# A change to a kernel

A Trainium2 kernel in raw Bass. Each change is traced through the code before it is run; then its result is given, and at the end why.

## The inputs

From the reference program:

~~~python
D_MODEL = 1024
BATCH = 1
SEQ = 256
DEPTH = 2
DEC_BATCH = 8
DEC_SEQ = 4
PAST_LEN = 2048
PAGE_SIZE = 128
MIX_WIDTH = D_MODEL
CONV_WIDTH = MIX_WIDTH // 2
CONV_K = 3
DN_HEADS = 4
DN_HEAD_DIM = (MIX_WIDTH - CONV_WIDTH) // DN_HEADS
DN_WIDTH = DN_HEADS * DN_HEAD_DIM
DN_CONV_K = 4
DN_CHUNK = 64
D_FF = 2816
N_EXPERTS = 8
TOP_K = 2
D_EXPERT = D_FF // 2
N_DENSE = (DEPTH + 1) // 2
N_MOE = DEPTH // 2
DEEPNORM_ALPHA = (2.0 * DEPTH) ** 0.25
DEEPNORM_BETA = (8.0 * DEPTH) ** -0.25
LN_EPS = 1e-5
RMS_EPS = 1e-6
OFF_CB = 0
OFF_CC = OFF_CB + CONV_WIDTH
OFF_CH = OFF_CC + CONV_WIDTH
OFF_QKV = OFF_CH + CONV_WIDTH
OFF_Z = OFF_QKV + 3 * DN_WIDTH
OFF_BETA = OFF_Z + DN_WIDTH
OFF_A = OFF_BETA + DN_HEADS
P_TOTAL = OFF_A + DN_HEADS
kernel_name = 'hymba_conv_gdn_deepnorm_adaln_step'
F32 = jnp.float32
_drawn_inputs = setup_inputs
def setup_inputs(seed: int = 0) -> dict:
    key = jax.random.key(seed)
    ks = jax.random.split(key, 32)
    nrm = jax.random.normal
    d = D_MODEL
    dt = jnp.exp(jax.random.uniform(ks[10], (DEPTH, DN_HEADS), F32, np.log(1e-3), np.log(1e-1)))
    return {
        'x_prompt': nrm(ks[0], (BATCH, SEQ, d), F32),
        'x_sample': nrm(ks[1], (DEC_BATCH, DEC_SEQ, d), F32),
        'state_conv': nrm(ks[2], (DEPTH, DEC_BATCH, CONV_K - 1, CONV_WIDTH), F32),
        'state_dn_conv': nrm(ks[3], (DEPTH, DEC_BATCH, DN_CONV_K - 1, 3 * DN_WIDTH), F32),
        'state_dn': 0.1 * nrm(ks[4], (DEPTH, DEC_BATCH, DN_HEADS, DN_HEAD_DIM, DN_HEAD_DIM), F32),
        'c_prompt': nrm(ks[5], (BATCH, d), F32),
        'c_sample': nrm(ks[6], (DEC_BATCH, d), F32),
        'w_in': nrm(ks[7], (DEPTH, d, P_TOTAL), F32) * d ** -0.5,
        'conv_w': nrm(ks[8], (DEPTH, CONV_K, CONV_WIDTH), F32) * CONV_K ** -0.5,
        'dn_conv_w': nrm(ks[9], (DEPTH, DN_CONV_K, 3 * DN_WIDTH), F32) * DN_CONV_K ** -0.5,
        'a_log': jnp.log(jax.random.uniform(ks[11], (DEPTH, DN_HEADS), F32, 1.0, 16.0)),
        'dt_bias': dt + jnp.log(-jnp.expm1(-dt)),
        'dn_norm_w': 1.0 + 0.02 * nrm(ks[12], (DEPTH, DN_HEAD_DIM), F32),
        'w_out': nrm(ks[13], (DEPTH, MIX_WIDTH, d), F32) * MIX_WIDTH ** -0.5 * DEEPNORM_BETA,
        'w_ada': nrm(ks[14], (DEPTH, d, 6 * d), F32) * d ** -0.5 * 0.2,
        'b_ada': 0.02 * nrm(ks[15], (DEPTH, 6 * d), F32),
        'ln_g': 1.0 + 0.02 * nrm(ks[16], (DEPTH, 2, d), F32),
        'ln_b': 0.02 * nrm(ks[17], (DEPTH, 2, d), F32),
        'w_ff_gate': nrm(ks[18], (N_DENSE, d, D_FF), F32) * d ** -0.5,
        'w_ff_up': nrm(ks[19], (N_DENSE, d, D_FF), F32) * d ** -0.5,
        'w_ff_down': nrm(ks[20], (N_DENSE, D_FF, d), F32) * D_FF ** -0.5 * DEEPNORM_BETA,
        'w_router': nrm(ks[21], (N_MOE, d, N_EXPERTS), F32) * d ** -0.5,
        'b_router': 0.01 * nrm(ks[22], (N_MOE, N_EXPERTS), F32),
        'w_exp_gate': nrm(ks[23], (N_MOE, N_EXPERTS, d, D_EXPERT), F32) * d ** -0.5,
        'w_exp_up': nrm(ks[24], (N_MOE, N_EXPERTS, d, D_EXPERT), F32) * d ** -0.5,
        'w_exp_down': nrm(ks[25], (N_MOE, N_EXPERTS, D_EXPERT, d), F32) * D_EXPERT ** -0.5 * DEEPNORM_BETA,
    }
def setup_inputs(seed=0):
    import zlib
    import numpy as np
    out = dict(_drawn_inputs(seed))
    spreads = {}
    factors = {'dn_norm_w': 7.359, 'b_router': 4.078}
    for name, (base, spread) in spreads.items():
        noise = np.random.default_rng([zlib.crc32(name.encode()), seed]).standard_normal(out[name].shape)
        drawn = base * np.exp(spread * noise) if base else spread * noise
        out[name] = jnp.asarray(drawn.astype(out[name].dtype))
    for name, factor in factors.items():
        out[name] = (out[name] * factor).astype(out[name].dtype)
    return out
~~~

## The kernel

This version passes the check below. Parts that the changes do not touch are left out, as marked.

~~~python
from contextlib import ExitStack
import concourse.bass as bass
from concourse import mybir
F32 = mybir.dt.float32
F32R = mybir.dt.float32r
ALU = mybir.AluOpType
ACT = mybir.ActivationFunctionType
AX_X = mybir.AxisListType.X
P = 128
D = 1024
KT = D // P
NP_ = 256
NSEQ = 8
NT = 4
NS = NSEQ * NT
N = NP_ + NS
DEPTH = 2
CW = 512
CT = CW // P
H = 4
QT = 3 * H
CK, DK = 3, 4
CE = NP_ + CK - 1 + NSEQ * (NT + CK - 1)
DE = NP_ + DK - 1 + NSEQ * (NT + DK - 1)
DS0 = NP_ + DK - 1
CS0 = NP_ + CK - 1
PTOT = 3592
FF = 2816
FT = FF // P
NE = 8
DX = FF // 2
XT = DX // P
QTR = KT // 2
ALPHA = (2.0 * DEPTH) ** 0.25
LN_EPS = 1e-5
RMS_EPS = 1e-6
NU = 9
DEC = 8
C1U = [1, 3, 5, 7, 8]
BLK = 2048
RAW = 6
SPLIT = 2
W_IN = [('k', 8), ('k', 9), ('q', 6), ('q', 7), ('v', 10), ('v', 11),
        ('z', 12), ('z', 13), ('c', 2), ('h', 4), ('c', 3), ('h', 5), ('b', 0), ('b', 1)]
ADA_CB = 6 * D // 512
LEVELS = [2, 4, 8, 16, 32, 64]
W_HI = [0, 1, 2, 4, 5, 6, 7, 3]
W_LOW = [0, 1, 4, 5, 6, 7, 2, 3]
GRP = {'A': (2, 3, [0, 1, 2, 3]), 'B': (6, 7, [4, 5, 6, 7])}
UNIT = 32
MOVING = 2 * N // UNIT - 1
NSLOT = (NE + MOVING) * UNIT
TT = 96
NTT = N // TT
SETS = 7
PER = P // UNIT
assert NE + MOVING == PER * (SETS - 1) + 1
WIDTH = [512, 512, 384]
RING = 3
XS = [(kind, c, k) for c in range(len(WIDTH)) for kind in ('gate', 'up') for k in range(KT)]
XS += [('down', h, k) for h in range(2) for k in range(XT)]
NX = len(XS)
# ... lines 63 to 72 stand in the diff
    return [j for j in range(MOVING) if j not in act_copies(s) + pool_copies(s)]
def width(s):
    return WIDTH[XS[s][1]] if XS[s][0] != 'down' else 512
def set_of(j):
    return NE // PER + j // PER
def order(s):
    return [0, 1, 6, 2, 3, 4, 5] if s == NX - 1 else list(range(SETS))
def set_done(s, t):
# ... lines 81 to 95 stand in the diff
EARLY = 3
ACT_UG = [0, 1, 2, 3, 4, 6, 8, 10, 12, 14]
DVE_UG = [5, 7, 9, 11, 13, 15]
WIDE = (512, 512, P)
ROUTER_PE = ("logits_made", "logits_turned", "placed")
ROUTER_DVE = ("logits_shifted", "sel_made")
FIRST3 = (7, 0)
def paired(l, c):
    return (l, c // 4) == (0, 0)
def ada_ends(l, c):
    return c % 2 == 1 if paired(l, c) else c % 4 == 3
def steps_of():
    s = [('start',), ('params',)]
    ada = [(l, c) for l in range(DEPTH) for c in range(ADA_CB)]
    last = []
    def more_ada(n=1):
        for _ in range(n):
            if ada:
                a = ada.pop(0)
                if last:
                    s.append(('adaT', *last.pop()))
                s.append(('ada', *a))
                if ada_ends(*a):
                    last.append(a)
    def flush():
        if last:
            s.append(('adaT', *last.pop()))
    def tile(l, m, t):
        s.append(('pt', l, m, t))
    for l in range(DEPTH):
        if l == 0:
            more_ada(2)
            flush()
            s.append(('u', 0, -1))
            more_ada()
            s.append(('st_in', 0))
            more_ada()
            flush()
        fill = [(m, t) for m in range(6, 14) for t in range(2)]
        def filler(n=1):
            for _ in range(n):
                ahead = fill[1:2] if fill[0] < (8, 0) else fill[1:3] if fill[0] == (8, 0) else fill[2:3]
                s.extend(('ts', l, *x) for x in ahead if fill[0] >= FIRST3)
                tile(l, *fill.pop(0))
        def cv(g, h):
            s.append(('cv', l, g, h))
        def solve(k, lev):
            s.append((k, l, lev, 'A'))
            s.append((k, l, lev, 'B'))
            if lev == 2:
                s.append((k, l, lev, 'C'))
        def step(k, lev, half):
            s.append((k, l, lev, half))
        def one(*names):
# ... lines 150 to 346 left out
        elif s[0] in ('pt', 'wo') and s[3] == 0:
# ... lines 348 to 368 left out
NORM_DVE = ("sum", "sum_squares", "uab", "mean", "centre0", "centre1", "var", "centre2",
# ... lines 370 to 397 left out
LOADS = []
# ... lines 399 to 410 left out
def slot_freed(slot):
    kind, v = LOADS[max(x for x in range(len(LOADS)) if x % RAW == slot)]
    if kind == 'lo':
        return lo_of(v)
    return ("bank_full1", v) if kind == 'tile' else ("ada_used", v + 1)
# ... lines 416 to 427 left out
def program(nc, ins, outs, steps=None):
    steps = STEPS if steps is None else steps
    with ExitStack() as ctx:
# ... lines 431 to 433 left out
        def S(name):
            if name not in sems:
                sems[name] = ctx.enter_context(nc.semaphore(name))
            return sems[name]
# ... lines 438 to 595 left out
        SGX = nc.alloc_sbuf_tensor_at("SGX", [P, SETS - 1, 512], F32, offset=uh_at)
# ... lines 597 to 602 left out
        OH = at_m("OH", 2 * NTT * D, [TT, NTT, NSLOT + P - UNIT], F32R)
        HX = at_m("HX", 0, [P, XT * NSLOT])
        o = max(XT * NSLOT, 2 * NTT * D + NTT * (NSLOT + P - UNIT))
        CPU = at_m("CPU", o, [P, 512]); o += 512
        UG = at_m("UG", o, [P, KT, NSLOT])
        YH = at_m("YH", o, [P, SETS, 512], F32R)
        YL = at_m("YL", o + SETS * 512, [P, SETS, 512], F32R); o += 2 * SETS * 512
        assert KT * NSLOT <= 2 * SETS * 512
        ST = at_m("ST", o, [P, SETS, N], F32R); o += SETS * N
        GLB = at_m("GLB", o, [P, 2, D]); o += 2 * D
        ZT = at_m("ZT", o, [P, 512]); o += 512 + 224
        XAL = at_m("XAL", o, [P, 2, KT])
        BS = at_m("BS", o, [P, 3, 2, 6]); o += 40
        MV = at_m("MV", o, [P, 3, 2]); o += 8
        RS = at_m("RS", o, [P, 3]); o += 8
        GSL = at_m("GSL", o, [P, SETS]); o += 8
        OWN = at_m("OWN", o, [P, SETS]); o += 8
        MASK4 = at_m("MASK4", o, [P, PER]); o += 8
        M2 = at_m("M2", o, [TT, NTT, 3]); o += 16
        G3 = at_m("G3", o, [P, SETS, 3]); o += 24
        GQ = at_m("GQ", o, [P, SETS, 6 * NTT]); o += 6 * NTT * SETS + 2
        o = max(o, (221280 - mask_at) // 4)
        GLQ = at_m("GLQ", o, [P, 2, 2 * P])
        IOTA = at_m("IOTA", o, [TT, NSLOT]); o += NSLOT
        IDX = at_m("IDX", o, [P, NE]); o += NE
        PR = at_m("PR", o, [TT, NTT, NE]); o += NTT * NE
        EQ = at_m("EQ", o, [TT, NTT, NE]); o += NTT * NE
        SELP = at_m("SELP", o, [TT, 2 * NTT + 1, NE]); o += (2 * NTT + 1) * NE
        SEL = SELP[:, NTT:2 * NTT, :]
        SE = at_m("SE", o, [TT, 2, NTT, NE]); o += 2 * NTT * NE
        SLOT = at_m("SLOT", o, [TT, NTT, NE]); o += NTT * NE
        OVER = at_m("OVER", o, [TT, NTT, NE]); o += NTT * NE
        SAME = at_m("SAME", o, [P, UNIT])
        PICK = at_m("PICK", o, [TT, 2, NTT, NE]); o += 2 * NTT * NE
        S12 = at_m("S12", o, [TT, 2 * NTT]); o += 8
        G12 = at_m("G12", o, [TT, 2 * NTT]); o += 8
        RED = at_m("RED", o, [TT, 8]); o += 8
        FOURTH = at_m("FOURTH", o, [P, PER, UNIT])
        BEFORE = at_m("BEFORE", o, [TT, NE, NE]); o += NE * NE
        TMP8 = at_m("TMP8", o, [TT, NE, NE]); o += NE * NE
        UNITS = at_m("UNITS", o, [TT, NE]); o += NE
        AHEAD = at_m("AHEAD", o, [TT, NE]); o += NE
        ENDS = at_m("ENDS", o, [TT, NE]); o += NE
        SHIFT = at_m("SHIFT", o, [TT, NE]); o += NE
        FIRST = at_m("FIRST", o, [TT, NE]); o += NE
        BEYOND = at_m("BEYOND", o, [TT, NE]); o += NE
        TMPX = at_m("TMPX", o, [TT, MOVING, NE]); o += MOVING * NE
        XIDF = at_m("XIDF", o, [TT, MOVING]); o += MOVING + 7
        IDM = at_m("IDM", o, [TT, NTT, TT + 6], F32R); o += NTT * (TT + 6) + 6
        GSEQ = at_m("GSEQ", o, [P, KT, NS]); o += KT * NS
        XID = at_m("XID", o, [TT, MOVING], mybir.dt.int32); o += MOVING + 7
        block = ctx.enter_context(nc.Block())
        def weights(s, j):
            if j < NE:
                return XW[:, s % RING, j, 0:width(s)]
# ... lines 658 to 665 stand in the diff
        def x_loaded(engine, s, half):
            engine.wait_ge(S(f"x_full{(2 * s + half) % RAW}"), 16 * (s // RING + 1))
        def ug_read(engine, v):
            if v in ACT_UG:
                engine.wait_ge(S("ug_read_act"), ACT_UG.index(v) + 1)
            else:
                engine.wait_ge(S("ug_read_dve"), DVE_UG.index(v) + 1)
        def walk(fn):
            fills = [0] * 8
            for i, s in enumerate(steps):
                fn(s, i, list(fills))
                for b, n in banks_of(s).items():
                    fills[b] += n
        def w_src(s):
            l, m = s[1], s[2]
            if s[0] == 'pt':
                c = W_IN[m][1] * 256
                return ins['w_in'][l, :, c:c + 256].rearrange("(k p) n -> p k n", p=P)
            return ins['w_out'][l, :, m * 256:m * 256 + 256].rearrange("(k p) n -> p k n", p=P)
        @block.sync
        def _(sp):
            owner = []
            def freed_by(kind):
                k, v = kind
                if k == 'lo':
                    return lo_of(v)
                return ("bank_full1", v) if k == 'tile' else ("ada_used", v + 1)
            def load(dst_cols, src, kind):
                n = len(owner)
                if n >= RAW:
                    name, v = freed_by(owner[n - RAW])
                    sp.wait_ge(S(name), v)
                sp.dma_start(dst_cols, src).then_inc(S(f"raw_full{n % RAW}"), 16)
                owner.append(kind)
            def step(s, i, base):
                n, m, a = POS[i]
                k = s[0]
                l = s[1] if len(s) > 1 else 0
                if k == 'start':
                    for c in range(3):
                        rows = min(P, N - c * P)
                        src = ins['x_prompt'][0, c * P:(c + 1) * P, :] if c < 2 else \
                            ins['x_sample'].rearrange("s t d -> (s t) d")
                        sp.dma_start(XIN[0:rows, c, :], src).then_inc(S("x_loaded"), 16)
                    sp.dma_start(CIN[0:1, :], ins['c_prompt']).then_inc(S("c_loaded"), 16)
                    sp.dma_start(CIN[1:9, :], ins['c_sample']).then_inc(S("c_loaded"), 16)
                    sp.wait_ge(S("pin_cleared"), 1)
                    for dst, src in (
                            (PIN[0:96, 0, :], ins['b_ada'].rearrange("l (j p) -> (l j) p", p=P)),
                            (PIN[0:32, 1, :], ins['ln_g'].rearrange("l i (j p) -> (l i j) p", p=P)),
                            (PIN[32:64, 1, :], ins['ln_b'].rearrange("l i (j p) -> (l i j) p", p=P)),
                            (PIN[64:66, 1, :], ins['dn_norm_w']),
                            (PIN[96:120, 1, :], ins['conv_w'].rearrange("l k (j p) -> (l k j) p", p=P)),
                            (PIN[0:96, 2, :], ins['dn_conv_w'].rearrange("l k (j p) -> (l k j) p", p=P))):
                        sp.dma_start(dst, src).then_inc(S("p_loaded"), 16)
                    sp.dma_start(ROW[0:1, 0:8], ins['dt_bias'].rearrange("(o l) h -> o (l h)", o=1)).then_inc(S("p_loaded"), 16)
                    sp.dma_start(ROW[0:1, 8:16], ins['a_log'].rearrange("(o l) h -> o (l h)", o=1)).then_inc(S("p_loaded"), 16)
                    with nc.allow_non_contiguous_dma("eight columns of w_in"):
# ... lines 724 to 775 left out
                elif k == 'moe':
                    w_of = {'gate': ins['w_exp_gate'], 'up': ins['w_exp_up'], 'down': ins['w_exp_down']}
                    for s_, (kind, c, k_) in enumerate(XS):
                        for half in range(2):
# ... lines 780 to 788 left out
                            src = w_of[kind][0, PER * half:PER * half + PER, k_ * P:k_ * P + P, 512 * c:512 * c + width(s_)]
                            sp.dma_start(XW[:, s_ % RING, PER * half:PER * half + PER, 0:width(s_)],
# ... lines 791 to 794 left out
                        if s_ in (RING + 1, RING + 2):
                            src = ins[('ln_g', 'ln_b')[s_ - RING - 1]][l, 1:2, :].rearrange("o (h q j) -> q o h j", h=2, q=PER)
                            for q in range(PER):
                                sp.dma_start(GLQ[UNIT * q:UNIT * q + UNIT, s_ - RING - 1, :].rearrange("p (h j) -> p h j", h=2),
                                             src[q].broadcast_to([UNIT, 2, P])).then_inc(S("p_loaded"), 16)
                    sp.wait_ge(S("y_done"), 3)
                    dst = outs[1].rearrange("s t (h q j) -> q (s t) h j", h=2, q=PER)
                    for q in range(PER):
                        sp.dma_start(dst[q], ZO[UNIT * q:UNIT * q + UNIT, 2, 0:2 * P].rearrange("p (h j) -> p h j", h=2)).then_inc(
                            S("y2_stored"), 16)
                    sp.wait_ge(S("y2_stored"), 16 * PER)
            walk(step)
        @block.gpsimd
        def _(pool):
# ... lines 809 to 880 left out
            unit = {j: pool.value_load(XID[0:1, j:j + 1], min_val=0, max_val=NE - 1) for j in POOL_MORE}
# ... lines 882 to 891 left out
        def _(pe):
# ... lines 893 to 952 left out
            def step(s, i, base):
# ... lines 954 to 1155 left out
                elif k == 'X':
# ... lines 1157 to 1167 left out
                    else:
# ... lines 1169 to 1171 left out
                        for x, u in enumerate(us):
                            for to, up, down in corners(s[2]):
                                mm = pe.matmul(bank[GRP[s[3]][to]][down, x * s[2]:x * s[2] + s[2]], MT[up, u, down], Tm[up, u, up],
                                               start=True, stop=True)
                                if x == len(us) - 1:
                                    mm.then_inc(full[GRP[s[3]][to]], 1)
                elif k == 'Y' and s[2] >= 32:
                    us = GRP[s[3]][2]
                    for to in ((0, 1) if s[2] == 32 else (0,)):
                        pe.wait_ge(read[GRP[s[3]][to]], base[GRP[s[3]][to]])
                    for to in ((0, 1) if s[2] == 32 else (1,)):
                        fill(base, GRP[s[3]][to])
                    for x, u in enumerate(us):
                        v = slice(x * s[2], x * s[2] + s[2])
                        for to, up, down in corners(s[2]):
                            b = GRP[s[3]][to if s[2] == 32 else 1]
# ... lines 1188 to 1277 left out
                elif k == 'lnm':
# ... lines 1279 to 1283 left out
                    pe.wait_ge(S("norm_dve"), norm_count(NORM_DVE, which, "sum"))
# ... lines 1285 to 1350 left out
                elif k == 'moe':
# ... lines 1352 to 1425 left out
                        if c == 0:
                            for v in range(EARLY):
                                piece(v, 0, 1)
                    for c in range(1, NTT):
                        pe.wait_ge(S("utl_made"), c + 1)
                        for v in range(EARLY):
                            mm = piece(v, c, 1)
                            if c == NTT - 1:
                                mm.then_inc(S("ug_full"), 1)
                    for v in range(EARLY, NUG):
                        if v == EARLY + 1:
                            pe.wait_ge(S("uth_made"), 6)
                            pe.wait_ge(S("utl_made"), 6)
                        if v == KT:
                            pe.wait_ge(S("onehot_made"), NTT + 1)
                        if v >= KT:
                            ug_read(pe, v - KT)
                        for x in range(2):
                            for c in range(NTT):
                                mm = piece(v, c, x)
                        mm.then_inc(S("ug_full"), 1)
                    def set_waits(s_, t):
                        kind, c, k_ = XS[s_]
                        if t < NE // PER:
                            x_loaded(pe, s_, t)
                        else:
                            pe.wait_ge(S("act_copied"), copied(act_copies, s_, t))
                            pe.wait_ge(S("dve_copied"), copied(dve_copies, s_, t))
                            pe.wait_ge(S("pool_copied"), copied(pool_copies, s_, t))
                        if s_ == 0:
                            ug_read(pe, KT + UG_BANK.index(t))
                        if k_ == 0 and kind == 'up':
                            pe.wait_ge(S("gate_read"), SETS * c + t + 1)
                        elif s_ > 0 and k_ == 0 and kind == 'gate':
                            pe.wait_ge(S("up_read"), SETS * (c - 1) + t + 1)
                        elif k_ == 0 and c == 0 and kind == 'down':
                            pe.wait_ge(S("up_read"), SETS * 2 + t + 1)
                            pe.wait_ge(S("h_turned"), turned(1, SETS - 1))
                        elif k_ == 0 and kind == 'down':
                            pe.wait_ge(S("yl_made"), t + 1)
                        if s_ == DOWN0 + KT and t == 0:
                            pe.wait_ge(S("h_turned"), turned(2, SETS - 1))
                    def unit_set(s_, t):
                        kind, c, k_ = XS[s_]
                        set_waits(s_, t)
                        units = range(PER * t, PER * t + PER if t < SETS - 1 else PER * t + 1)
                        if kind == 'down':
                            for q in range(PER):
                                if t < SETS - 1:
                                    u = PER * t + q
                                    to, w_ = bank[t][UNIT * q:UNIT * q + UNIT, :], weights(s_, u)
                                else:
                                    u = PER * t
                                    to, w_ = bank[t][UNIT * q:UNIT * q + UNIT, 0:P], weights(s_, u)[:, q * P:q * P + P]
# ... lines 1480 to 1486 stand in the diff
                                first = groups * x % PER
                                at_ = groups * x // PER * n_
                                for q in range(groups):
                                    g_ = first + q
# ... lines 1491 to 1497 stand in the diff
                            pe.wait_ge(S("share_made"), 1)
                        else:
                            pe.wait_ge(S("share_read"), t)
                        for c in range(NTT):
                            mm = pe.matmul(bank[7][:, c * (TT + 6):c * (TT + 6) + TT + 6], OH[:, c, t * P:t * P + P], IDM[:, c, :],
                                           start=True, stop=True)
                        return mm
                    def turn_x(c, h):
                        for j in range(4):
                            if c < 2:
                                mm = pe.transpose(bank[7][:, j * P:j * P + P], xT[:, 4 * h + j, c * P:c * P + P], ident[:, :])
                            else:
                                mm = pe.matmul(bank[7][NS * j:NS * j + NS, 0:P], xT[:, 4 * h + j, NP_:N], ident[:, :], start=True, stop=True)
                        return mm
                    def scatter(b, c, t, ts):
                        for y, of in enumerate((YH, YL)):
                            for q in range(1 if c < 2 else PER):
                                to, st, w_ = (bank[b][:, :], ST[:, t, c * P:c * P + P], of[:, t, :]) if c < 2 else \
                                    (bank[b][NS * q:NS * q + NS, 0:P], ST[:, t, NP_:N].bitcast(F32),
                                     of[:, t, q * P:q * P + P].bitcast(F32))
                                mm = pe.matmul(to, st, w_, start=(t == ts[0] and y == 0), stop=(t == ts[-1] and y == 1))
                        return mm
                    def out(c):
                        pe.wait_ge(S("yl_made"), SETS)
                        for t in range(SETS):
                            mm = scatter(7, c, t, range(SETS))
                        return mm
                    for s_ in range(NX):
                        for t in order(s_):
                            unit_set(s_, t)
                            if (s_, t) in AT7:
                                what, *of = AT7[s_, t]
                                pe.wait_ge(read[7], base[7] + IN7.index(AT7[s_, t]))
                                if AT7[s_, t] == ('mask', 0):
                                    ug_read(pe, KT + UG_BANK.index(7))
                                if AT7[s_, t] == ('rest', 0, 0):
                                    pe.wait_ge(S("share_read"), SETS)
                                if what == 'mask':
                                    mm = mask(*of)
                                elif what == 'rest':
                                    mm = turn_x(*of)
                                else:
                                    mm = out(*of)
                                mm.then_inc(full[7], 1)
                    pe.wait_ge(read[7], base[7] + len(IN7))
                    for c in range(3):
                        for x, t in enumerate(order(NX - 1)):
                            if c == 0:
                                pe.wait_ge(S("yl_made"), SETS + x + 1)
                            mm = scatter((7, 0, 1)[c], c, t, order(NX - 1))
                        mm.then_inc(S("y_full"), 1)
                    pe.wait_ge(S("y_parts"), 1)
                    pe.matmul(bank[2][:, 0:2], FOURTH[:, :, :].rearrange("p q i -> p (q i)"), MV[:, 2, :], start=True,
                              stop=True).then_inc(S("y_summed"), 1)
            walk(step)
        @block.scalar
        def _(act):
# ... lines 1555 to 1582 left out
            def step(s, i, base):
# ... lines 1584 to 1852 left out
                elif k == 'moe':
# ... lines 1854 to 1865 left out
                    for x, (to, src) in enumerate(((GT[:, 0, :], bank[7][:, :]), (GT[:, 1, :], bank[6][:, :]),
                                                   (GTQ[:, :, :], bank[7][:, 0:2 * P].rearrange("p (h j) -> p h j", h=2)))):
                        act.wait_ge(S("rows_full"), x + 1)
                        act.copy(to, src).then_inc(S("rows_read"), 1)
# ... lines 1870 to 1890 left out
                    for s_ in range(NX):
                        kind, c, k_ = XS[s_]
                        w_ = width(s_)
                        for t in order(s_):
                            if k_ == LASTK[kind] and kind == 'gate':
                                act.wait_ge(S("x_set"), set_done(s_, t))
                                if c > 0:
                                    act.wait_ge(S("h_turned"), turned(c - 1, t))
                                dst, src = (SGX[:, t, 0:w_], bank[t][:, 0:w_]) if t < SETS - 1 else \
                                    (SGU[:, 0:w_ // PER], bank[t][:, 0:w_ // PER])
                                act.activation(dst, src, ACT.Silu).then_inc(S("gate_read"), 1)
                            elif k_ == LASTK[kind] and kind == 'down':
# ... lines 1903 to 1923 left out
                            if (s_, t) not in AT7:
                                continue
                            what, *of = AT7[s_, t]
                            if what == 'mask':
                                read7(AT7[s_, t])
                                act.copy(ST[:, of[0], :].rearrange("p (c w) -> p c w", c=NTT),
                                         bank[7][:, 0:NTT * (TT + 6)].rearrange("p (c w) -> p c w", c=NTT)[:, :, 0:TT]).then_inc(read[7], 1)
                            elif what == 'rest':
                                read7(AT7[s_, t])
                                act.wait_ge(S("h_turned"), turned(len(WIDTH) - 1, SETS - 1))
                                x, h = of
# ... lines 1935 to 1949 left out
        def _(dve):
# ... lines 1951 to 2012 left out
            def step(s, i, base):
# ... lines 2014 to 2065 left out
                elif k == 'ba2':
# ... lines 2067 to 2070 left out
                    for kind in range(2):
                        dve.tensor_copy(w(16 * kind, 8).rearrange("p (h c) -> p c h", c=2), tk[:, 0:2, kind, :])
# ... lines 2073 to 2284 left out
                elif k == 'X':
                    b, _, us = GRP[s[3]]
                    n_ = len(us)
                    if s[2] >= 32:
                        for to, up, down in corners(s[2]):
                            b = GRP[s[3]][to]
# ... lines 2291 to 2293 left out
                        for to, _, _ in corners(s[2]):
                            dve.wait_ge(read[GRP[s[3]][to]], base[GRP[s[3]][to]] + 1)
                        return
                elif k == 'Y':
                    b, bt, us = GRP[s[3]]
                    n_ = len(us)
                    if s[2] >= 32:
                        for to, up, down in corners(s[2]):
                            b = GRP[s[3]][to if s[2] == 32 else 1]
# ... lines 2303 to 2309 left out
                        for to, _, _ in corners(s[2]):
                            b = GRP[s[3]][to if s[2] == 32 else 1]
# ... lines 2312 to 2477 left out
                elif k == 'moe':
# ... lines 2479 to 2484 left out
                    then(dve.tensor_scalar(BEFORE[:, :, :], BEFORE[:, :, :], float(UNIT), None, ALU.mult))
                    dve.tensor_scalar(FIRST[:, :], low_, float(UNIT), float(-UNIT), ALU.mult, ALU.add)
                    dve.tensor_scalar(BEYOND[:, :], low_, float(-UNIT), float(NE * UNIT), ALU.mult, ALU.add)
# ... lines 2488 to 2494 left out
                    for q in range(PER):
                        op = dve.tensor_scalar(OWN[UNIT * q:UNIT * q + UNIT, SETS - 1:SETS], OWN[UNIT * q:UNIT * q + UNIT, 0:1],
                                               -1.0, NSLOT - UNIT + P - UNIT * q + 1.0, ALU.mult, ALU.add)
                    then(op)
                    dve.tensor_scalar(OWN[:, 0:1], OWN[:, 0:1], -1.0, P + 1.0, ALU.mult, ALU.add)
                    then(dve.tensor_reduce(MASK4[:, :], ident[:, :].rearrange("p (q j) -> p q j", q=PER), AX_X, ALU.add))
# ... lines 2501 to 2527 left out
                    then(dve.tensor_tensor(TMP8[:, :, :], rep(bank[6][0:TT, 7 * NE:8 * NE], 2, NE),
                                           rep(IOTA[:, UNIT - 1:NE * UNIT:UNIT], 1, NE), ALU.is_gt))
# ... lines 2530 to 2534 left out
                    then(dve.scalar_tensor_tensor(OVER[:, :, :], place, UNIT + 0.5, rep(SHIFT[:, :], 1, NTT), ALU.is_gt, ALU.mult))
                    dve.nop().then_inc(S("place_read"), 1)
                    then(dve.tensor_tensor(SLOT[:, :, :], SLOT[:, :, :], OVER[:, :, :], ALU.add))
                    def picked(to, src):
                        then(dve.tensor_tensor(PICK[:, :, :, :], rep(src, 1, 2), SE[:, :, :, :], ALU.mult))
                        then(dve.tensor_reduce(to.rearrange("p (x c) -> p x c", x=2), PICK[:, :, :, :], AX_X, ALU.add))
# ... lines 2541 to 2570 left out
                    dve.tensor_copy(OH[:, :, NSLOT:].rearrange("p c (q w) -> p c q w", w=UNIT),
                                    rep(OH[:, :, NSLOT - UNIT:NSLOT].bitcast(F32), 2, PER - 1))
                    then(dve.scalar_tensor_tensor(ENDS[:, :], UNITS[:, :], float(UNIT), AHEAD[:, :], ALU.mult, ALU.add))
                    then(dve.tensor_tensor(TMPX[:, :, :], rep(ENDS[:, :], 1, MOVING),
                                           rep(IOTA[:, UNIT - 1:MOVING * UNIT:UNIT], 2, NE), ALU.is_lt))
# ... lines 2576 to 2596 left out
                    dve.wait_ge(S("nst_stored"), 64 * DEPTH)
                    x_loaded(dve, 0, 0)
                    x_loaded(dve, 0, 1)
                    js = dve_copies(0)
                    for v in DVE_UG:
                        dve.wait_ge(S("ug_full"), v + 1)
                        c0, c1 = UG_CUT[v // KT], UG_CUT[v // KT + 1]
                        dve.tensor_copy(UG[:, v % KT, c0:c1], bank[UG_BANK[v % KT]][:, 0:c1 - c0]).then_inc(S("ug_read_dve"), 1)
                        if v == 7:
                            gates()
                        for _ in range(2 if v in (11, 15) else 1):
                            j = js.pop(0)
                            unit[j] = dve.value_load(XID[0:1, j:j + 1], min_val=0, max_val=NE - 1)
                            copy(0, j)
                    def mixed(b, c, h, signal, n_):
                        w_ = WIDE[c]
                        v = slice(w_ * h, w_ * h + w_)
                        gt = GT[:, h, :] if c < 2 else GTQ[:, h, :]
                        dve.tensor_tensor(ZT[:, 0:w_], bank[b][:, 0:w_], gt, ALU.mult).then_inc(signal, 1)
                        dve.wait_ge(signal, n_)
                        then(dve.tensor_tensor(ZO[:, c, v], ZT[:, 0:w_], ZO[:, c, v], ALU.add))
                        return dve.bn_stats(BS[:, c, h, :], ZO[:, c, v])
                    for s_ in range(NX):
                        kind, c, k_ = XS[s_]
                        w_ = width(s_)
                        if s_ == RING + 1:
                            then(dve.tensor_reduce(SAME[:, :], ident[:, :].rearrange("p (q i) -> p i q", q=PER), AX_X, ALU.add))
                            then(dve.tensor_scalar(FOURTH[:, :, :], rep(SAME[:, :], 1, PER), 1.0 / PER, None, ALU.mult))
                        for t in order(s_):
                            if k_ == LASTK[kind] and kind == 'up':
                                dve.wait_ge(S("x_set"), set_done(s_, t))
                                dve.wait_ge(S("gate_read"), SETS * c + t + 1)
                                v, src = (SGX[:, t, 0:w_], bank[t][:, 0:w_]) if t < SETS - 1 else \
                                    (SGU[:, 0:w_ // PER], bank[t][:, 0:w_ // PER])
                                dve.tensor_tensor(v, v, src, ALU.mult).then_inc(S("up_read"), 1)
                            elif k_ == LASTK[kind] and kind == 'down':
                                if t < SETS - 1:
                                    dve.wait_ge(S("yh_made"), SETS * c + order(s_).index(t) + 1)
                                    dve.scalar_tensor_tensor(YL[:, t, :], bank[t][:, :], GSL[:, t:t + 1], YH[:, t, :].bitcast(F32),
                                                             ALU.mult, ALU.subtract).then_inc(S("yl_made"), 1)
                                else:
                                    dve.wait_ge(S("x_set"), set_done(s_, t))
                                    dve.scalar_tensor_tensor(ZT[:, :].rearrange("p (q j) -> p q j", q=PER), rep(bank[t][:, 0:P], 1, PER),
                                                             GSL[:, t:t + 1], rep(MASK4[:, :], 2, P),
                                                             ALU.mult, ALU.mult).then_inc(S("spread"), 1)
                                    dve.wait_ge(S("yh_made"), SETS * c + order(s_).index(t) + 1)
                                    dve.tensor_tensor(YL[:, t, :], ZT[:, :], YH[:, t, :].bitcast(F32),
                                                      ALU.subtract).then_inc(S("yl_made"), 1)
                            js = [j for j in dve_copies(s_ + 1) if set_of(j) == t]
                            if js and s_ + 1 < NX:
                                dve.wait_ge(S("x_set"), set_done(s_, t))
                                x_loaded(dve, s_ + 1, 0)
                                x_loaded(dve, s_ + 1, 1)
                                for j in js:
                                    copy(s_ + 1, j)
# ... lines 2652 to 2658 stand in the diff
                                        for b in range(2):
                                            dve.transpose(to[64 * b:64 * b + 64, h, :, :, :],
                                                          src[64 * h:64 * h + 64, b, :, :, :]).then_inc(S("h_turned"), 1)
                                else:
                                    dve.transpose(h_of(x, PER * y), SGU[:, 0:WIDTH[x] // PER]).then_inc(S("h_turned"), 1)
                            if (s_, t) not in AT7:
                                continue
# ... lines 2666 to 2675 stand in the diff
                                    then(dve.tensor_tensor(OWN[:, :], OWN[:, :], G3[:, :, 1], ALU.mult))
                                    dve.tensor_tensor(GSL[:, :], G3[:, :, 2], OWN[:, :], ALU.add).then_inc(S("gsl_made"), 1)
                            elif what == 'out':
                                dve.wait_ge(full[7], base[7] + IN7.index(AT7[s_, t]) + 1)
                                then(mixed(7, of[0], 0, read[7], base[7] + IN7.index(AT7[s_, t]) + 1))
                    def side(c, x):
                        return GLB[:, x, :] if c < 2 else GLQ[:, x, :]
                    def centred(c):
                        v = ZO[:, c, 0:2 * WIDE[c]]
                        then(dve.scalar_tensor_tensor(v, v, MV[:, c, 0:1], side(c, 0), ALU.subtract, ALU.mult))
                    def closed(c):
                        v = ZO[:, c, 0:2 * WIDE[c]]
                        dve.wait_ge(S("ln_rstd"), 2 * DEPTH - 1 + 2 * c + 2)
                        dve.scalar_tensor_tensor(v, v, RS[:, c:c + 1], side(c, 1), ALU.mult, ALU.add).then_inc(S("y_done"), 1)
                    dve.wait_ge(S("p_loaded"), 160 + 32 + 32 * PER)
                    for c in range(3):
                        dve.wait_ge(S("y_full"), c + 1)
                        then(mixed((7, 0, 1)[c], c, 1, S("y_read"), c + 1))
                        if c < 2:
                            dve.bn_aggr(MV[:, c, :], BS[:, c, :, :]).then_inc(S("y_made"), 1)
                        else:
                            then(dve.bn_aggr(MV[:, c, :], BS[:, c, :, :]))
                            dve.scalar_tensor_tensor(MV[:, 2, 1:2], MV[:, 2, 0:1], MV[:, 2, 0:1], MV[:, 2, 1:2], ALU.mult,
                                                     ALU.add).then_inc(S("y_parts"), 1)
                        if c == 0:
                            dve.wait_ge(S("y_made"), 1)
                            centred(0)
                    dve.wait_ge(S("y_made"), 2)
                    centred(1)
                    dve.wait_ge(S("y_summed"), 1)
                    then(dve.tensor_copy(MV[:, 2, :], bank[2][:, 0:2]))
                    dve.scalar_tensor_tensor(MV[:, 2, 1:2], MV[:, 2, 0:1], MV[:, 2, 0:1], MV[:, 2, 1:2], ALU.mult,
                                             ALU.subtract).then_inc(S("y_made"), 1)
                    closed(0)
                    closed(1)
                    dve.wait_ge(S("y_made"), 3)
                    centred(2)
                    closed(2)
            walk(step)
_INS = ['x_prompt', 'x_sample', 'state_conv', 'state_dn_conv', 'state_dn', 'c_prompt', 'c_sample',
        'w_in', 'conv_w', 'dn_conv_w', 'a_log', 'dt_bias', 'dn_norm_w', 'w_out', 'w_ada', 'b_ada', 'ln_g', 'ln_b',
        'w_ff_gate', 'w_ff_up', 'w_ff_down', 'w_router', 'b_router', 'w_exp_gate', 'w_exp_up', 'w_exp_down']
_OUTS = [(1, NP_, D), (NSEQ, NT, D), (DEPTH, 1, CK - 1, CW), (DEPTH, 1, DK - 1, QT * P), (DEPTH, 1, H, P, P),
         (DEPTH, NSEQ, CK - 1, CW), (DEPTH, NSEQ, DK - 1, QT * P), (DEPTH, NSEQ, H, P, P)]
def kernel(**inputs):
    import numpy as _np
    import concourse.bacc as _bacc
    from concourse import mybir as _mybir
    from concourse.bass_utils import run_bass_kernel_spmd as _run
    nc = _bacc.Bacc("TRN2", target_bir_lowering=False, num_devices=1)
    arrays, ins, outs = {}, {}, []
    for name in _INS:
        a = _np.ascontiguousarray(inputs[name])
        arrays[f"in_{name}_dram"] = a
        ins[name] = nc.dram_tensor(f"in_{name}_dram", a.shape, _mybir.dt.from_np(a.dtype), kind="ExternalInput").ap()
    for i, shape in enumerate(_OUTS):
        outs.append(nc.dram_tensor(f"out_{i}_dram", shape, _mybir.dt.float32, kind="ExternalOutput").ap())
# ... lines 2733 to 2735 left out
~~~

## The check

Each version is built for the chip and then run in the instruction-level simulator with its race detector on. The run must end, and the outputs must be finite and agree with the reference within bounds. A version can fail by a data race, a semaphore race, a deadlock, NaN or inf, wrong values, a read of memory that it has not written, or a refusal by the build. The simulator fills memory that was never written with NaN and refuses most reads of bytes that still belong to an earlier tile.

## Change 1, to the kernel above

~~~diff
--- before.py
+++ after.py
@@ -63,10 +63,10 @@
 LASTK = {'gate': KT - 1, 'up': KT - 1, 'down': XT - 1}
 DOWN0 = XS.index(('down', 0, 0))
 DOWN1 = XS.index(('down', 1, 0))
-POOL_USUAL, POOL_MORE = [8, 14], [3, 6, 8, 12, 14, 16]
+POOL_USUAL, POOL_SOME, POOL_MORE = [8, 14], [6, 8, 12, 14, 16], [3, 6, 8, 12, 14, 16]
 MORE = (DOWN0, DOWN1, DOWN1 + 1)
 def pool_copies(s):
-    return POOL_MORE if s in MORE else POOL_USUAL
+    return POOL_MORE if s in MORE else POOL_SOME if DOWN0 < s < DOWN0 + 8 else POOL_USUAL
 def act_copies(s):
     return [j for j in range(1, 14, 2) if j not in pool_copies(s)]
 def dve_copies(s):
@@ -81,15 +81,23 @@
     return SETS * s + order(s).index(t) + 1
 def copied(of, s, t):
     return sum(len(of(x)) for x in range(s)) + sum(set_of(j) <= t for j in of(s))
-AT7 = {(2, t): ('mask', t) for t in range(SETS)}
+AT7 = {(3 + t, 4): ('mask', t) for t in range(SETS)}
 for _x in range(6):
-    AT7[DOWN0 + 6 + _x // 3, 2 * (_x % 3)] = ('rest', _x % 3, _x // 3)
+    AT7[(DOWN0 + 8, DOWN0 + 9, DOWN1 + 1, DOWN1 + 5, DOWN1 + 6, DOWN1 + 7)[_x], 4] = ('rest', _x % 3, _x // 3)
 for _c in range(3):
-    AT7[DOWN1 + 2 + _c, 0] = ('out', _c)
+    AT7[DOWN1 + 2 + _c, 4] = ('out', _c)
 IN7 = [('iota',)] + [AT7[_at] for _at in sorted(AT7)]
 TURN = {(2 * KT * (_c + 1) + 1 + _t, 3): (_c, _t) for _c in range(2) for _t in range(SETS - 1)}
 TURN |= {(2 * KT * (_c + 1) + SETS - 1, 5): (_c, SETS - 1) for _c in range(2)}
-TURN |= {(DOWN0 + 1 + _t // 2, 2 + 3 * (_t % 2)): (2, _t) for _t in range(SETS)}
+TURN |= {(DOWN0 + 1 + (_t + 1) // 2, (2, 5)[_t % 2]): (2, _t) for _t in range(4)}
+TURN |= {(DOWN0 + 4, 2): (2, 4), (DOWN0 + 5, 2): (2, 5), (DOWN0 + 6, 2): (2, 6)}
+def groups_of(c, t):
+    if t == SETS - 1:
+        return PER
+    return 1 if (c, t) in ((2, 4), (2, 5)) else 2
+TURNS = [(c, t) for c in range(len(WIDTH)) for t in range(SETS)]
+def turned(c, t):
+    return sum({1: 16, 2: 4, PER: 1}[groups_of(*x)] for x in TURNS[:SETS * c + t + 1])
 UG_CUT = (0, NSLOT // 2, NSLOT)
 NUG = 2 * KT
 UG_BANK = (0, 6, 7, 1, 2, 3, 4, 5)
@@ -658,8 +666,6 @@
             return CPU[:, 0:width(s)] if j == NE + MOVING - 1 else CP[:, j - NE, 0:width(s)]
         def split_columns(s, u, n):
             return weights(s, u).rearrange("p (j q i) -> p q j i", q=n, i=UNIT)
-        def turned(c, t):
-            return (PER * (SETS - 1) + 1) * c + min(PER * (t + 1), PER * (SETS - 1) + 1)
         def h_of(c, u, n=1):
             first = c * (PER * (SETS - 1) + 1) * WIDTH[0] // PER + u * WIDTH[c] // PER
             return HX[:, first:first + n * WIDTH[c] // PER]
@@ -1480,7 +1486,7 @@
                                 h_ = h_of(k_ // 4, u)[:, k_ % 4 * UNIT:k_ % 4 * UNIT + UNIT]
                                 mm = pe.matmul(to, h_, w_, start=(k_ == 0), stop=(k_ == LASTK[kind]))
                         else:
-                            groups = 2 if t < SETS - 1 else PER
+                            groups = groups_of(c, t)
                             n_ = width(s_) // groups
                             for x, u in enumerate(units):
                                 w_ = split_columns(s_, u, groups)
@@ -1491,7 +1497,7 @@
                                     mm = pe.matmul(bank[t][UNIT * g_:UNIT * g_ + UNIT, at_:at_ + n_],
                                                    UG[:, k_, UNIT * u:UNIT * u + UNIT], w_[:, q, :, :],
                                                    start=(k_ == 0 and at_ == 0),
-                                                   stop=(k_ == LASTK[kind] and u + PER // groups > units[-1]))
+                                                   stop=(k_ == LASTK[kind] and x + PER // groups >= len(units)))
                         mm.then_inc(S("x_set"), 1)
                     def mask(t):
                         if t == 0:
@@ -2652,7 +2658,14 @@
                             if (s_, t) in TURN:
                                 x, y = TURN[s_, t]
                                 dve.wait_ge(S("up_read"), SETS * x + y + 1)
-                                if y < SETS - 1:
+                                if groups_of(x, y) == 1:
+                                    to = h_of(x, PER * y, PER).rearrange("p (u j w) -> p u j w", u=PER, w=UNIT)
+                                    src = SGX[:, y, 0:WIDTH[x]].rearrange("p (j r w) -> p r j w", r=PER, w=UNIT)
+                                    for q in range(PER):
+                                        for r in range(PER):
+                                            dve.transpose(to[UNIT * r:UNIT * r + UNIT, q, :, :],
+                                                          src[UNIT * q:UNIT * q + UNIT, r, :, :]).then_inc(S("h_turned"), 1)
+                                elif y < SETS - 1:
                                     to = h_of(x, PER * y, PER).rearrange("p (z h j w) -> p h z j w", z=2, h=2, w=UNIT)
                                     src = SGX[:, y, 0:WIDTH[x]].rearrange("p (z j b w) -> p b z j w", z=2, b=2, w=UNIT)
                                     for h in range(2):
@@ -2666,10 +2679,10 @@
                             what, *of = AT7[s_, t]
                             if what == 'mask':
                                 dve.wait_ge(read[7], base[7] + IN7.index(AT7[s_, t]) + 1)
-                                dve.tensor_copy(GQ[:, t, :].rearrange("p (c x) -> p c x", c=NTT),
+                                dve.tensor_copy(GQ[:, of[0], :].rearrange("p (c x) -> p c x", c=NTT),
                                                 bank[7][:, 0:NTT * (TT + 6)].rearrange("p (c w) -> p c w", c=NTT)[:, :, TT:]).then_inc(
                                                     S("share_read"), 1)
-                                if t == SETS - 1:
+                                if of[0] == SETS - 1:
                                     dve.wait_ge(S("share_read"), SETS)
                                     then(dve.tensor_reduce(G3[:, :, :], GQ[:, :, :].rearrange("p t (c x) -> p t x c", x=3), AX_X, ALU.add))
                                     then(dve.tensor_tensor(OWN[:, :], OWN[:, :], G3[:, :, 0], ALU.is_equal))
~~~

### Trace

1. Hunks in order.
 - Hunk 1 adds `POOL_SOME`. For 48<s<56, Pool takes copies 6, 8, 12, 14 and 16 (CP, CPU; `pool_copied`, `dve_copied`).
 - Hunk 2 spreads the bank-7 jobs of `AT7` (masks, rests, outs), re-times `TURN` for c=2, and adds `groups_of` and a module-level `turned` for `h_turned`.
 - Hunk 3 drops the local `turned`.
 - Hunk 4 makes the group count 1 for (2,4) and (2,5) (banks 4 and 5).
 - Hunk 5 rewrites `stop`.
 - Hunk 6 adds a 16-transpose branch from SGX to HX.
 - Hunk 7 indexes GQ and the closing test by `of[0]`.

2. Constants: KT=8, XT=11, MOVING=17, NSLOT=800, NX=70, DOWN0=48, DOWN1=59.

3. Pool copies. Are both sides of the split consistent? `dve_copies` returns whatever is in neither `act_copies` nor `pool_copies`. For s=49..55 the even copies 6, 12 and 16 therefore leave DVE, and ACT keeps its seven odd ones. `set_of` gives 3, 4, 5, 5, 6 for 6, 8, 12, 14, 16, ascending, so `copied(pool_copies, s, t)` counts them in issue order. Registers: `unit = {... for j in POOL_MORE}` holds all five. DVE loads its units from `dve_copies(0)`, which is 0,2,4,6,10,12,15,16: eight values against six trips with two doubled, unchanged. The Pool loop and the XW reload waits are left out. The printed PE waits on all three copy counters adapt through the functions.

4. Order of `IN7`. Sorted keys give the masks at (3,4)..(9,4), rest(0,0) at 56, rest(1,0) at 57, rest(2,0) at 60, outs 0..2 at 61..63, and rest(0..2,1) at 64..66. The total is still 1+7+6+3=17, so the bank-7 fill count is the same.

5. Does an `out` read ZO before its rest? `out(c)` needs only half h=0, and all three h=0 rests precede index 61. PE waits `read[7]` at `base[7] + IN7.index(...)` before each fill, so DVE's wait on `full[7]` for out 0 follows ACT's read of rest(2,0). The exact ACT rest instruction is left out. The h=1 halves are read after `y_full`, which follows PE's wait for `base[7] + len(IN7)`.

6. Does `read[7]` now have mixed incrementers in an ambiguous order? DVE increments it for outs, then ACT for rests 64..66. ACT's next increment needs the next fill, and that fill waits for DVE's previous increment. Every increment is chained through PE, so no wait can be met by the wrong one.

7. Masks: first trip at (3,4). PE finishes set 4 of s=3 and fills bank 7; ACT copies ST and increments; DVE waits for `read[7]` at index+1, copies GQ[:,0] and increments `share_read`. The next mask waits `share_read >= t`. Last trip at (9,4): `of[0] == SETS - 1` runs the reduction after `share_read` 7. With the old loop variable t=4 this would never run and GQ would fill one row only; both places use `of[0]`. No cycle arises at (7,4): Silu for sets 0..4 precedes ACT's copy, and DVE waits only on work that PE can reach with copies already made in trip 6.

8. Buffers whose reads moved later. Masks read OH, at 6144..8832, beneath HX columns 6400..8800 and the end of the c=1 part. The first HX turn is at (17,3), and DVE passed the mask of (9,4) before it. GLQ lies over IOTA, SAME over PICK, and FOURTH over BEFORE/TMP8, all rewritten around s=4 and 5. The masks read OH, IDM, GQ, G3 and OWN, none of which shares those offsets. ST follows YL and does not meet UG (6400 ≤ 7168).

9. Rests read `xT` until 66 rather than 55. Could YH/YL, written at s=58, cover it? YH/YL exceed UG by 768 words and ST follows directly. An xT of 8×288=2304 words touching the tail would also touch UG or ST, both written before the older rests. That route closes. Where ZO and xT are allocated is left out.

10. YL lifetime: `out` waits `yl_made >= SETS`, met at s=58. The outs end at 63. YH/YL are rewritten at s=69 after `x_set` from later matmuls, and the Trainium skill's TensorE page says MATMULs start and complete in program order.

11. Group count 1, c=2, t=4: n_=384, and w_ is [P,1,12,32]. Unit x=0 gives first=0, at_=0, partitions 0..31, columns 0..383. x=2 gives first=2, at_=0. x=3 gives first=3, partitions 96..127. `start` is set once per quadrant at k=0. The Trainium skill's PSUM page limits the clearing to the bank and the written quadrants, so the four units do not disturb each other. `stop`: x+4>=4 always. For count 2, x+2>=4 holds from x=2, as before; for set 6, 1>=1. 384 columns fit the bank, and Silu and the product read exactly 0:384.

12. Turn layout. Partition 32q+token of SGX holds unit 16+q, and column j·128+r·32+w is the hidden index. The down pass wants hidden j·128+p on partition p=32r+w and column j·32+token of `h_of(2,u)`. `to` is [P,u=4,j=3,w=32], and `src[32q.., r, :, :]` is [32,3,32]. Each 32×32 block j is transposed into rows 32r, unit q, block j: correct. Last trip q=r=3: source 96..127 into 96..127. The count-2 branch already crosses partition halves with the same instruction. One input leaves no two-input quadrant hazard.

13. Counts: 16 increments per count-1 set match `{1: 16}`. turned(0,6)=25, turned(1,6)=50, turned(2,6)=50+16+32+1=99.

14. `TURN` for c=2: t0 (49,2), t1 (50,5), t2 (50,2), t3 (51,5), then t4 (52,2), t5 (53,2), t6 (54,2). DVE hence turns t2 before t1, contrary to what prefix counts assume. Does a wait use turned(2,1)? The printed waits are turned(c-1,t) with c-1 in 0,1, and turned(2,6). Only the total counts for c=2, and it is reached at 54.

15. PE's wait for 99 is at s=56, and ACT's is at the rest of (56,4). Both come after DVE's trip 54, which needs only earlier `x_set` values and loads. No cycle.

16. Weighing: no printed line fails. The riskiest access is the 16-transpose write into HX for sets 4 and 5, closed by `turned(2, SETS - 1)`=99 before k_=8. Residual risk lies in the unseen Pool loop and the ZO/xT placement. The forecast is a pass.

Verdict before the run: it passes the check (chance of passing: 87 in 100).

### Result

The version passed the check. It also gave the right result on a Trainium2 chip.

## Why change 1 passed

A near version deadlocked:

~~~text
DeadlockException: Deadlock detected!
simulate(): machine quiescent with 25 timeline(s) still parked — deadlock:
  Core 0: ACT is stuck at I-14384 (Activation, kernel.py:1912): gsl_made (Sem233) is 0 and must be >= 1. Nothing found on this core adds to it.
  Core 0: DVE is stuck at I-18240 (TensorScalarPtr, kernel.py:2641): yh_made (Sem234) is 0 and must be >= 1. ACT I-14384 (Activation, kernel.py:1912) would add 1, but ACT is stuck at it; 13 more instructions would add to it.
  Core 0: PE is stuck at I-11358 (Matmult, kernel.py:1487): yl_made (Sem201) is 0 and must be 
~~~

From that version to this one:

~~~diff
--- before.py
+++ after.py
@@ -2680,8 +2680,8 @@
                             if what == 'mask':
                                 dve.wait_ge(read[7], base[7] + IN7.index(AT7[s_, t]) + 1)
-                                dve.tensor_copy(GQ[:, t, :].rearrange("p (c x) -> p c x", c=NTT),
+                                dve.tensor_copy(GQ[:, of[0], :].rearrange("p (c x) -> p c x", c=NTT),
                                                 bank[7][:, 0:NTT * (TT + 6)].rearrange("p (c w) -> p c w", c=NTT)[:, :, TT:]).then_inc(
                                                     S("share_read"), 1)
-                                if t == SETS - 1:
+                                if of[0] == SETS - 1:
                                     dve.wait_ge(S("share_read"), SETS)
                                     then(dve.tensor_reduce(G3[:, :, :], GQ[:, :, :].rearrange("p t (c x) -> p t x c", x=3), AX_X, ALU.add))
~~~

The easiest place to break was the mask branch on DVE. The old table, `{(2, t): ('mask', t) ...}`, ran mask `t` in the loop trip of set `t`, so the loop variable doubled as the mask number. The new table, `{(3 + t, 4): ('mask', t) ...}`, runs every mask at set 4 of s = 3 to 9, so the loop variable is 4 in all seven.

`GQ[:, of[0], :]` and `if of[0] == SETS - 1:` take the number from the job instead. The seven masks then fill rows 0 to 6, and the last one, at (9, 4), waits for `share_read` 7, builds G3, OWN and GSL and adds to `gsl_made`.

The near version differs only in these two lines. With `t == SETS - 1`, 4 is never 6, so the only printed increment of `gsl_made` is never issued. The message agrees: ACT I-14384 waits for `gsl_made` at 0 and "Nothing found on this core adds to it". DVE I-18240 then waits for `yh_made`, which ACT would add, and PE I-11358 for `yl_made`, which DVE would add. With the condition alone repaired, `GQ[:, t, :]` would still write only row 4 (not run).

The rule, that a wait needs an instruction that reaches it, comes from the code and the message.

The trace in hindsight. The forecast was right. Step 7 decided it: it put t = 4 into the old condition and found that the closing block "would never run" and that GQ "would fill one row only", which is the near version's deadlock.

Recounted: 17 entries in `IN7`; `turned` 25, 50 and 99; OH at 6144 to 8832; turns ending at s = 54, ahead of the waits at 56.

Step 16 called the 16 transposes riskiest; the near run shows the mask index as another place to break. Step 3 left the Pool loop and the XW reload waits open, step 5 ACT's rest code and step 9 the place of ZO and xT. The pass and the right result on the chip settle these for the inputs run.

To carry over. When jobs in a schedule table move to a fixed loop position, check every use of the loop variable in the job's branch, as index and as last-trip condition. An increment behind such a condition must still be reached by some trip.
